# A change to a kernel

A Trainium2 kernel in raw Bass. Each change is traced through the code before it is run; then its result is given, and at the end why.

## The inputs

From the reference program:

~~~python
D_MODEL = 1024
BATCH = 1
SEQ = 256
DEPTH = 1
D_MIX = D_MODEL
D_ATT = D_MIX // 2
ATT_HEAD_DIM = 64
ATT_HEADS = D_ATT // ATT_HEAD_DIM
D_MLSTM = D_MIX - D_ATT
MLSTM_HEADS = 4
MLSTM_HEAD_DIM = D_MLSTM // MLSTM_HEADS
IN_WIDTH = 3 * D_ATT + 4 * D_MLSTM + 2 * MLSTM_HEADS
MOBA_BLOCK = 256
MOBA_TOPK = 3
MOBA_Q_CHUNK = 32
ROPE_THETA = 10000.0
MLSTM_CHUNK = 128
CONV_WIDTH = 4
N_GROUPS = 4
EXPERTS_PER_GROUP = 8
N_EXPERTS = N_GROUPS * EXPERTS_PER_GROUP
TOP_K_EXPERTS = 2
D_EXPERT = 512
MOE_BLOCK_ROWS = 256
NORM_EPS = 1e-6
NEG_INF = -1e30
DEPTH_2 = 2
N_MIXERS = 2
GRID_W = 64
Q_BLOCK = 128
EPS = 1e-6
A_HEAD_DIM = 64
A_N_HEADS = D_MODEL // (2 * A_HEAD_DIM)
A_ROT = A_HEAD_DIM // 4
ROPE_THETA_1D = 500000.0
B_HEAD_DIM = 128
B_N_HEADS = D_MODEL // B_HEAD_DIM
B_N_KV = max(1, B_N_HEADS // 4)
B_GROUP = B_N_HEADS // B_N_KV
ROPE_THETA_AXIAL = 10000.0
D_FF = -(-8 * D_MODEL // (3 * 256)) * 256
N_A_LAYERS = (DEPTH_2 + 1) // 2
N_B_LAYERS = DEPTH_2 // 2
def setup_inputs(seed=0):
    out = dict(first_inputs(seed))
    for name, value in second_inputs(seed + 1).items():
        if name != "x":
            out[name + "_2"] = value
    return out
def setup_inputs(seed=0):
    import zlib
    import numpy as np
    out = dict(_drawn_inputs(seed))
    spreads = {}
    factors = {'norm1_g': 8.0,
     'conv_b': 8.0,
     'attn_out_g': 8.0,
     'mlstm_out_g': 8.0,
     'norm2_g': 5.324,
     'b_rg': 8.0,
     'b_re': 8.0,
     'norm_f_g': 2.743,
     'ada_b_2': 3.591,
     'norm1_g_2': 8.0,
     'norm2_g_2': 7.206,
     'a_lam_k1_2': 4.352,
     'a_lam_q2_2': 64.0,
     'a_lam_k2_2': 200.0,
     'a_subln_g_2': 8.0,
     'b_qnorm_g_2': 8.0,
     'b_knorm_g_2': 8.0,
     'final_g_2': 7.179}
    for name, (base, spread) in spreads.items():
        noise = np.random.default_rng([zlib.crc32(name.encode()), seed]).standard_normal(out[name].shape)
        drawn = base * np.exp(spread * noise) if base else spread * noise
        out[name] = jnp.asarray(drawn.astype(out[name].dtype))
    for name, factor in factors.items():
        out[name] = (out[name] * factor).astype(out[name].dtype)
    return out
~~~

## The kernel

This version passes the check below. Parts that the changes do not touch are left out, as marked.

~~~python
import numpy as np
import concourse.bass as bass
from concourse import mybir
from contextlib import ExitStack
F32 = mybir.dt.float32
F32R = mybir.dt.float32r
I32 = mybir.dt.int32
U32 = mybir.dt.uint32
ALU = mybir.AluOpType
ACT = mybir.ActivationFunctionType
AX = mybir.AxisListType
D = 1024
NK = 8
EPS = 1e-6
RING = 4
NSP = 4
WB = 4096
WORK = 24448
# ... lines 19 to 34 left out
CN = C_NF + 8
R_BR, R_LAM, R_QN, R_KN = 0, 40, 296, 424
RN = 552
U_ADA, U_IN, U_OUT, U_AQKV, U_AWO, U_BQKV, U_BWO, U_FIN, U_FOUT = 0, 36, 43, 45, 51, 53, 56, 58, 80
K_ID, K_ONE = 0, 128
K_M3, K_MT, K_U, K_BD, K_HS, K_IO = 256, 640, 768, 896, 1024, 1536
K_INV, K_CA, K_SA, K_CRC, K_SRC = 1568, 1632, 1664, 1696, 1952
# ... lines 42 to 68 left out
    src = np.concatenate([-np.sin(ar), np.sin(ar), -np.sin(ac), np.sin(ac)], 1)
# ... lines 70 to 76 left out
class Rec:
    def __init__(self, sem, step, marked=False):
        self.sem, self.step, self.marked, self.value = sem, step, marked, 0
class Queue:
    def __init__(self, eng, sem, gsem):
        self.eng, self.sems, self.g = eng, (sem, gsem), 0
        self.ops = []
        self.cur = self.ops
    def wait(self, recs):
# ... lines 86 to 93 left out
    def dma(self, sem, out, in_, after=()):
        self.wait(after)
        r = Rec(sem, 16, True)
        self.cur.append(("op", self.eng.dma_start, (out, in_), {}, r))
        return r
def count(ops, at):
    for o in ops:
        if o[0] == "op" and o[4].marked:
            r = o[4]
            at[r.sem.name] = at.get(r.sem.name, 0) + r.step
            r.value = at[r.sem.name]
        elif o[0] == "if":
            count(o[3], at)
def emit(q, ops, seen):
    for o in ops:
        if o[0] == "wait":
            r = o[1]
            if seen.get(r.sem.name, 0) < r.value:
                q.eng.wait_ge(r.sem, r.value)
                seen[r.sem.name] = r.value
        elif o[0] == "op":
            ins = o[1](*o[2], **o[3])
            if o[4].marked:
                ins.then_inc(o[4].sem, o[4].step)
# ... lines 118 to 122 left out
class Banks:
# ... lines 124 to 126 left out
    def take(self):
        i, recs = self.free.pop(0)
        return i, self.b[i], recs
    def give(self, i, recs):
        self.free.append((i, list(recs)))
def program(nc, t, dbg=None):
    vt, sc, te, sy, gp = nc.vector, nc.scalar, nc.tensor, nc.sync, nc.gpsimd
    ctx = ExitStack()
    with ctx:
        def sb(name, shape, dt=F32):
            return ctx.enter_context(nc.sbuf_tensor(name, shape, dt))
        def sem(name):
            return ctx.enter_context(nc.semaphore(name))
        V = Queue(vt, sem("v_done"), sem("v_guard"))
        A = Queue(sc, sem("a_done"), sem("a_guard"))
        T = Queue(te, sem("t_done"), sem("t_guard"))
        S = Queue(sy, sem("s_done"), sem("s_guard"))
        G = Queue(gp, sem("g_done"), sem("g_guard"))
        QS = [V, A, T, S]
        ring = sb("ring", [128, RING, UNIT])
        ringsem = [sem(f"ring{i}") for i in range(RING + 4)]
        x = sb("x", [128, NK, 256])
        rows = sb("rows", [128, RN])
        cols = sb("cols", [128, CN])
# ... lines 151 to 157 stand in the diff
        csb = sb("csb", [128, 2, NK, 32])
        small = sb("small", [128, 760])
        bg = sb("bg", [4, 2])
        posi = sb("posi", [128, 2], I32)
        idx = sb("idx", [128, 2, 8], U32)
        idg = sb("idg", [128, 2, 8], U32)
        nreg = sb("nreg", [1, 2], I32)
        with nc.sbuf_tensor("mem", [128, WB + WORK], F32) as mem:
            pass
        memr = sb("memr", [128, WB + WORK], F32R)
        sp = memr[:, 0:WB].rearrange("p (z a n) -> p z a n", z=NSP, a=2)
        xT = x[:, :, :]
        PB = Banks([ctx.enter_context(nc.psum_tensor(f"ps{i}", [128, 512], F32)) for i in range(8)])
        ident = cst[:, K_ID:K_ID + 128]
        off = [0]
        def sm(n):
            o = off[0]
            off[0] += n
            assert off[0] <= 760, off[0]
            return small[:, o:o + n]
        def shaped(v, shape):
            if len(shape) == 2:
                v = v.rearrange("p (a b) -> p a b", a=shape[0])
            if len(shape) == 3:
                v = v.rearrange("p (a b c) -> p a b c", a=shape[0], b=shape[1])
            return v
        def span(o, *shape):
            n = int(np.prod(shape))
            assert o + n <= WORK
            return shaped(mem[:, WB + o:WB + o + n], shape)
        def region(o, n=8):
            return shaped(memr[:, WB + o:WB + o + 256 * n], (n, 256))
        def bc(ap, shape, axis):
# ... lines 191 to 199 stand in the diff
            S.dma(s_ld2, rows[:, :], t["rows"].partition_broadcast(128))
            S.dma(s_ld2, w40[:, :, :], t["w40"])
            S.dma(s_ld2, wgt[:, :, :], t["wgt"].rearrange("p (k n) -> p k n", k=8))
            S.dma(s_ld2, bg[:, :], t["bg"])
            return S.dma(s_ld2, posi[:, :], t["pos"])
        units = []
        dense = {}
        def packed(n, split):
# ... lines 208 to 211 left out
        def mixed(*seq):
            for u, n in seq:
                packed(u, whole[:n])
        ada = lambda i, n: (U_ADA + 12 * i + n, 0)
        mixed(ada(0, 0), ada(0, 2), (U_IN + 3, 8), ada(0, 1), ada(0, 3), (U_IN + 4, 8), ada(0, 4), (U_IN + 6, 8), ada(0, 5),
              (U_IN + 5, 8), ada(0, 6), (U_IN, 8), ada(0, 7), (U_IN + 1, 8), (U_IN + 2, 8), ada(0, 8), ada(1, 0), (U_OUT, 8),
              ada(0, 9), ada(1, 1), (U_OUT + 1, 8), ada(0, 10), ada(0, 11), ada(1, 2), ada(1, 3))
        for e in range(32):
# ... lines 220 to 234 stand in the diff
        def load_unit(slot, after):
            n = state["load"]
            if n >= len(units) or (slot >= RING and n >= moe_last):
                return
            state["load"] += 1
            state["recs"][n] = S.dma(ringsem[slot], slots[slot][:, 0:units[n].shape[1]], units[n], after=after)
# ... lines 241 to 245 left out
        def unit(view):
# ... lines 247 to 252 left out
            return v, state["recs"][n]
        def release(rec):
            slot = state["slot"][in_use.pop(0)]
            state["last"][slot] = rec
            load_unit(slot, [rec])
        in_use = []
        slabs = [(n, j) for n in sorted(dense) for j in dense[n]]
        st = {"made": 0, "used": 0, "hold": False}
# ... lines 261 to 268 stand in the diff
                z = st["made"] % NSP
                st["made"] += 1
                src = slots[state["slot"][n]][:, 512 * j:512 * j + 512]
                r = A(sc.activation, sp[:, z, 0, :], src, ACT.Copy, after=[state["recs"][n]] + sp_free[z])
                sp_rec[z] = V(vt.tensor_tensor, sp[:, z, 1, :], src, sp[:, z, 0, :], ALU.subtract, after=[r])
                if j == dense[n][-1]:
                    load_unit(state["slot"][n], [sp_rec[z]])
        def slab():
            stage()
            assert st["made"] > st["used"]
            z = st["used"] % NSP
            return (sp[:, z, 0, :], sp[:, z, 1, :]), sp_rec[z], z
        def slab_done(z, rec):
            sp_free[z] = [rec]
            st["used"] += 1
            stage()
            for g in list(side):
                if next(g, StopIteration) is StopIteration:
# ... lines 287 to 294 stand in the diff
        def use_tables(name):
            if tables[0] != name:
                tables[0] = name
                A(sc.preload_act_table_set, name)
        LOG_EXP, SILU = "natural_log_exp_and_others", "silu_and_others"
        def rsqrt(dst, src, scale, after, tmp):
            use_tables(LOG_EXP)
            r = A(sc.activation, tmp, src, ACT.Ln, bias=EPS, scale=scale, after=after)
            return A(sc.activation, dst, tmp, ACT.Exp, scale=-0.5, after=[r])
# ... lines 304 to 321 left out
        def ada_mm(i, n):
            w, ld = unit("cols")
            src = csb[:, 0 if i == 0 else 1, :, :]
            b, ps, fr = PB.take()
            for k in range(8):
                j = k % 4
                r = mm(ps[32 * j:32 * j + 32, :], src[:, k, :], w[:, k, :], k < 4, k >= 4,
                       after=([ld, cs_r[0 if i == 0 else 1]] + fr) if k == 0 else ())
            release(r)
            ada_made.append((i, n, b, ps, r))
        def ada_copy():
            while ada_made:
                i, n, b, ps, r = ada_made.pop(0)
                z = ada_n[0] % 2
                ada_n[0] += 1
                rc = A(sc.activation, rowb[:, z, :], ps[:, :], ACT.Copy, after=[r] + rowb_free[z])
                PB.give(b, [rc])
                ada_open.append((i, n, z, rc))
        def ada_unit(i, n):
            if len(ada_open) == 2:
                ada_close()
            ada_mm(i, n)
            ada_copy()
        def ada_close(all_=False):
            while ada_open:
                i, n, z, rc = ada_open.pop(0)
                rb = rowb[:, z, :]
                b, ps, fr = PB.take()
                for c in range(4):
                    r = T(te.transpose, ps[:, 128 * c:128 * c + 128], rb[:, 128 * c:128 * c + 128], ident,
                          after=[rc, ld_c1] + fr)
                view = ps[:, :].rearrange("p (c j r) -> p c j r", c=4, j=4)[:, :, :, 0]
                rv = V(vt.tensor_reduce, mcol[:, i, 4 * n:4 * n + 4], view, AX.X, ALU.add, after=[r])
                rv = V(vt.tensor_tensor, mcol[:, i, 4 * n:4 * n + 4], mcol[:, i, 4 * n:4 * n + 4],
                       cols[:, C_ADA + 48 * i + 4 * n:C_ADA + 48 * i + 4 * n + 4], ALU.add, after=[rv])
                rowb_free[z] = [r]
                PB.give(b, [rv])
                ada_rec[(i, n)] = rv
                if not all_:
                    return
# ... lines 362 to 369 left out
        def mm3(out, a, b, start, stop, after=()):
            mm(out, a[0], b[0], start, False, after=after)
            mm(out, a[0], b[1], False, False)
            return mm(out, a[1], b[0], False, stop)
        def project(x2, x_r, evac, order=tuple(range(8))):
            bk = [PB.take(), PB.take()]
            for kk, k in enumerate(order):
                w, ld, z = slab()
                for tt in range(2):
                    s = slice(128 * tt, 128 * tt + 128)
                    r = mm3(bk[tt][1][:, :], (x2[0][:, k, s], x2[1][:, k, s]), w, kk == 0, kk == 7,
                            after=bk[tt][2] + [ld, x_r[k]])
                slab_done(z, r)
                if kk == 2:
                    ada_close(True)
            outs = []
            for tt in range(2):
                v = evac(tt, bk[tt][1], [r])
                PB.give(bk[tt][0], [v])
                outs.append(v)
            return outs, r
# ... lines 391 to 413 left out
        ones = cst[:, K_ONE:K_ONE + 128]
        sq = span(20888, 4, 256)
        uu = span(21912, 3, 256)
        rB = span(22680, 256)
        h2 = (region(0), region(2048))
        hT = span(10264, 8, 256)
        sq_free = [[] for _ in range(4)]
        uu_free = [[] for _ in range(3)]
# ... lines 422 to 446 stand in the diff
                return A(sc.activation, dst, dst, ACT.Exp, scale=-0.5, after=[r])
        def gcol_of(i, half):
            return ([C_N1, C_N1B, C_N1B + 8] if half == 0 else [C_N2, C_N2B, C_N2B + 8])[i]
        def modulate_x(i, half, rB_r, x_r, hooks={}, scale=None, plain=False, recs=None):
            held, frees = None, list(h2_free)
            recs = {} if recs is None else recs
            rB_free.clear()
            split = i == 0 and half == 0
# ... lines 455 to 459 left out
            for c in range(8):
                z = c % 3
                if c in hooks:
                    if held and c == 4:
                        low(*held)
                        held = None
# ... lines 466 to 471 left out
                r = V(vt.scalar_tensor_tensor, out=uu[:, z, :], in0=xT[:, c, :], scalar=am[:, i, half, c:c + 1],
                      in1=rB, op0=ALU.mult, op1=ALU.mult, after=[rB_r, a_r, x_r[c]] + uu_free[z])
                rB_free[:] = [r]
                if plain:
                    recs[c] = A(sc.activation, hT[:, c, :], uu[:, z, :], ACT.Identity, bias=sh, after=[r] + frees)
                    uu_free[z] = [recs[c]]
                    continue
                ra = A(sc.activation, h2[0][:, c, :], uu[:, z, :], ACT.Identity, bias=sh, after=[r] + frees)
# ... lines 480 to 485 stand in the diff
            if held:
                low(*held)
            return recs
        def fold_out(a2, a_r, ks, i, half, x_r, norm=None):
            nt, q, w, z = len(ks), 0, None, None
            out = {}
            for n in range(8):
                b, ps, fr = PB.take()
                for kk, k in enumerate(ks):
# ... lines 495 to 497 left out
                    r = mm3(ps[:, 0:256], (w[0][:, c], w[1][:, c]), (a2[0][:, k, :], a2[1][:, k, :]), kk == 0,
                            kk == nt - 1, after=fr + [ld] + a_r[k])
                    q += 1
                    if q == 8 * nt and norm:
                        st["hold"] = True
                    if kk == nt - 1:
                        out[n] = V(vt.scalar_tensor_tensor, out=xT[:, n, :], in0=ps[:, 0:256],
                                   scalar=mcol[:, i, 24 * half + 16 + n:24 * half + 17 + n], in1=xT[:, n, :],
# ... lines 506 to 512 stand in the diff
                    if q % 4 == 0:
                        slab_done(z, r)
                if n == 0:
                    ada_close(True)
            return out, r
        def turn(src, src_r, dst, after, out, waits=0, n=4, scale=1.0):
            for _ in range(waits):
                yield
            for c2 in range(0, n, 2):
                b, ps, fr = PB.take()
                for c in range(c2, c2 + 2):
                    for tt in range(2):
                        r = T(te.transpose, ps[:, 256 * (c - c2) + 128 * tt:256 * (c - c2) + 128 * tt + 128],
                              src[:, tt, 128 * c:128 * c + 128], ident, after=fr + list(src_r))
                p3 = ps[:, :].rearrange("p (a b) -> p a b", a=2)
                if c2 % 4 or scale != 1.0:
                    v = A(sc.activation, dst[:, c2:c2 + 2, :], p3, ACT.Copy, scale=scale, after=[r] + list(after))
                else:
                    v = V(vt.tensor_copy, dst[:, c2:c2 + 2, :], p3, after=[r] + list(after))
                PB.give(b, [v])
                out.append(v)
                yield
        def paced(g, gaps):
            for k in gaps:
                for _ in range(k):
                    yield
                next(g, None)
                yield
        def chain(*gens):
            for g in gens:
                for _ in g:
                    yield
        def drain():
            while side:
# ... lines 547 to 565 stand in the diff
        c2_ = (region(13336), region(15384))
        qst, kst = span(13336, 2, 512), span(15384, 2, 512)
        cc, ssn = span(17432, 2, 64), span(17560, 2, 64)
        rw = span(17688, 8, 256)[0:4]
        kmt, stt, nbt, qW = (span(19736 + 512 * j, 4, 128) for j in range(4))
        EMb, dd = span(21784, 512), span(22296, 512)
        mb_ = span(22808, 2, 512)
# ... lines 573 to 575 left out
        h2_r = {}
# ... lines 577 to 587 left out
        def rope_tables():
# ... lines 589 to 616 left out
        def conv_copy(u, bk, r):
            outs = []
            for m2 in range(2):
                b, ps, _ = bk[m2]
                c0 = 4 * u + 2 * m2
                outs.append(A(sc.activation, cT[:, c0:c0 + 2, 3:259], ps[:, :].rearrange("p (m n) -> p m n", m=2),
                              ACT.Copy, after=[r]))
                PB.give(b, [outs[-1]])
            return outs
        def conv(u, copies):
            prev = None
            for c in range(4 * u, 4 * u + 4):
                wc = cols[:, C_CW + 4 * c:C_CW + 4 * c + 4]
                r = V(vt.tensor_scalar, qmT[:, c, :], cT[:, c, 0:256], wc[:, 0:1], cols[:, C_CB + c:C_CB + c + 1],
                      ALU.mult, ALU.add, after=[copies[c % 4 // 2], pad])
                r = V(vt.scalar_tensor_tensor, out=qmT[:, c, :], in0=cT[:, c, 1:257], scalar=wc[:, 1:2],
                      in1=qmT[:, c, :], op0=ALU.mult, op1=ALU.add, after=[r])
                yield
                for j in (2, 3):
                    r = V(vt.scalar_tensor_tensor, out=qmT[:, c, :], in0=cT[:, c, j:j + 256], scalar=wc[:, j:j + 1],
                          in1=qmT[:, c, :], op0=ALU.mult, op1=ALU.add, after=[r])
                yield
                if c % 2:
                    s = qmT[:, c - 1:c + 1, :]
                    conv_r[c] = conv_r[c - 1] = silu(s, s, [prev, r])
                prev = r
        IG, FP, T1, T2, CU, UU, MM, EM = range(8)
# ... lines 644 to 672 stand in the diff
            r = A(sc.activation, rw[:, T1, :], rw[:, T1, :], ACT.Ln, bias=1.0, scale=1.0, after=[r])
            yield
            r = V(vt.scalar_tensor_tensor, out=rw[:, T2, :], in0=rw[:, FP, :], scalar=0.0, in1=rw[:, T1, :],
                  op0=ALU.min, op1=ALU.subtract, after=[r])
            yield
            for c in range(2):
                s = slice(128 * c, 128 * c + 128)
                rc = V(vt.tensor_tensor_scan, rw[:, CU, s], cst[0:4, K_ONE:K_ONE + 128], rw[:, T2, s], 0.0, ALU.mult,
# ... lines 681 to 698 left out
        Eb, tm = span(4096, 2, 4, 128), span(5120, 2, 4, 128)
        heads4 = lambda v: v.rearrange("p (h n) -> p h n", h=4)
# ... lines 701 to 708 left out
        def mlstm():
# ... lines 710 to 739 left out
            for c in range(2):
# ... lines 741 to 764 left out
                dr = V(vt.scalar_tensor_tensor, out=dd, in0=ps[:, :], scalar=-1.0, in1=EMb, op0=ALU.mult, op1=ALU.max,
                       after=[r, er] + done)
                dr = V(vt.tensor_tensor, dd, ps[:, :], dd, ALU.max, after=[dr])
                PB.give(b, [dr])
                yield
                b, ps, fr = PB.take()
                for h in range(4):
                    r = mm(ps[:, 128 * h:128 * h + 128], vm[:, c, 128 * h:128 * h + 128], Eb[:, c, h, :], True, c == 0,
                           after=fr + [sv] + vm_r)
                    if c:
# ... lines 775 to 793 stand in the diff
                r = V(vt.tensor_tensor, c2_[1][:, 4:8, s], kmt, c2_[0][:, 4:8, s], ALU.subtract, after=[r])
                done = [r]
                for k in range(4, 8):
                    c_r[k].append(r)
                yield
        esum = sm(16).rearrange("p (h t) -> p h t", h=8)
        nmx = sm(16).rearrange("p (h t) -> p h t", h=8)
        sS, eS, eT, oB = span(17688, 2, 384), span(18456, 3, 384), span(19608, 2, 384), span(20376, 2, 256)
        qt_r, kt_r, va_r = [], [], []
        parts = ((0, 128), (128, 384))
        def attention_first():
# ... lines 805 to 850 left out
            def finish(ch):
# ... lines 852 to 863 left out
                ra = A(sc.activation, c2_[0][:, ch, :], uu[:, u, :], ACT.Copy, after=[r])
# ... lines 865 to 879 left out
        for _ in conv_step:
            pass
        copies = conv_copy(0, *conv_out)
        jobs = []
        def work():
            while jobs:
                g, n = jobs[0]
                for _ in range(n):
                    if next(g, StopIteration) is StopIteration:
# ... lines 889 to 899 stand in the diff
            o = omT[:, 2 * j:2 * j + 2, :]
            use_tables(SILU)
            ra = A(sc.activation, o, bk[j][1][:, :].rearrange("p (m n) -> p m n", m=2), ACT.Tanh, scale=0.5, after=[r])
            PB.give(bk[j][0], [ra])
            om_r.append(V(vt.tensor_scalar, o, o, 0.5, 0.5, ALU.mult, ALU.add, after=[ra]))
        ada_unit(0, 5)
        vm_r += project(h2, h2_r, lambda tt, ps, dep: A(sc.activation, vm[:, tt, :], ps[:, :], ACT.Copy, after=dep))[0]
        ada_unit(0, 6)
# ... lines 908 to 913 left out
        def rope_unit(store, dst, recs, scale):
            rec = []
            def ev(tt, ps, dep):
                X = ps[:, :].rearrange("p (h a n) -> p h a n", h=8, a=2)
# ... lines 918 to 926 left out
            last = project(h2, h2_r, ev)[1]
            side.append(turn(store, rec, dst, [], recs, 2, 4, scale))
            return last
        rope_fr = [[], []]
        rope_unit(qst, qT, qt_r, 0.125)
        ada_unit(0, 7)
        rope_unit(kst, kT, kt_r, 1.0)
# ... lines 934 to 945 stand in the diff
        for _ in at_:
            pass
        ada_close(True)
        ada_unit(0, 9)
        ada_unit(1, 1)
        nm = Norm()
        x_r, last = fold_out(c2_, c_r, (0, 1, 2, 3), 0, 0, wo1, nm)
        load_unit(RING + 1, [last])
# ... lines 954 to 971 left out
        free_a = [last]
        lg = sm(80).rearrange("p (t n) -> p t n", t=2)
        b, ps, fr = PB.take()
# ... lines 975 to 982 left out
        for tt in range(2):
# ... lines 984 to 1001 left out
        for tt in range(2):
# ... lines 1003 to 1012 left out
        for tt in range(2):
# ... lines 1014 to 1024 left out
        b, ps, fr = PB.take()
# ... lines 1026 to 1053 left out
        r2 = V(vt.tensor_scalar, extra, ps[:, 64:96], 32.5, None, ALU.is_gt)
# ... lines 1055 to 1059 left out
        r2 = V(vt.tensor_reduce, ntot, extra, AX.X, ALU.add, after=[r2])
# ... lines 1061 to 1147 left out
        r2 = V(vt.tensor_scalar, sc8[:, 16:18], pp, 1.0, None, ALU.add, after=[rp])
        r2 = V(vt.reciprocal, sc8[:, 16:18], sc8[:, 16:18], after=[r2])
        r2 = V(vt.tensor_tensor, ww[:, :, 0], sc8[:, 16:18], gw, ALU.mult, after=[r2, gw_r])
        ww_r = V(vt.tensor_tensor, ww[:, :, 1], ww[:, :, 0], pp, ALU.mult, after=[r2])
        for tt in range(2):
# ... lines 1153 to 1235 left out
        for gg in range(4):
            guard(4 * gg)
            if gg == 0:
# ... lines 1239 to 1260 left out
                S.wait([eidi_r])
# ... lines 1262 to 1271 left out
            for q in range(4):
# ... lines 1273 to 1277 left out
                for wname in ("w1", "w3"):
                    for half in range(2):
                        src = ("dyn", wname, half)
                        ld = Rec(s_ext, 16, True)
                        S.wait(hx_free)
# ... lines 1283 to 1294 left out
                for half in range(2):
                    ld = Rec(s_ext, 16, True)
                    S.wait(hx_free)
# ... lines 1298 to 1313 left out
        jb, fr = base_free.pop(0)
        join_t = mm(PB.b[jb][:, 0:32], ident, ident[:, 0:32], True, True, after=fr + [join_v, join_a])
        PB.free = [(i, r_ + [join_v, join_a]) for i, r_ in base_free] + [(jb, [])]
        joined = [join_v, join_a, join_t]
        for fr in xgT_free + Y_free + h_free + hTe_free + SwT_free + [Sw_free]:
# ... lines 1319 to 1328 left out
        sqX = span(8192, 8, 256)
        rB2 = span(18976, 256)
        x1_r, x_r2, sq_r = {}, {}, {}
        b, ps, fr = PB.take()
        for n in range(8):
# ... lines 1334 to 1340 left out
            r = mm(ps[:, 0:256], NF[:, n, :], sqX[:, n, :], n == 0, n == 7, after=fr + [sq_r[n], nf_r])
        nf_last = r
        ada_mm(1, 4)
        r = A(sc.activation, rB, ps[:, 0:256], ACT.Ln, bias=EPS * EPS, scale=1.0 / D, after=[r])
        PB.give(b, [r])
        rB_r = A(sc.activation, rB, rB, ACT.Exp, scale=-0.5, after=[r])
        h2_r = modulate_x(1, 0, rB_r, x1_r, {3: ada_copy}, scale=am1_r)
        r = A(sc.activation, lam[:, 0:2], lam[:, 0:2], ACT.Exp, after=[lam_in])
# ... lines 1349 to 1359 stand in the diff
            yield
            for n in range(8):
                x_r[n] = V(vt.scalar_tensor_tensor, out=xT[:, n, :], in0=xT[:, n, :], scalar=cols[:, C_NF + n:C_NF + n + 1],
                           in1=rB2, op0=ALU.mult, op1=ALU.mult, after=[r, x1_r[n]])
                yield
        act2 = (region(4096, 22), region(9728, 22))
        c2_ = (region(16448), region(18496))
        gtmp = span(15360, 4, 256)
        x_r = {}
        stat = [sm(64), sm(64)]
        for i in (1, 2):
            nps = 2 if i == 1 else 1
            if i == 1:
                vb, qT, kT = span(4096, 2, 1024), span(6144, 8, 256), span(8192, 8, 256)
# ... lines 1374 to 1376 left out
            else:
                kvb, qst1 = span(4096, 2, 512), [span(5120, 2, 512), span(6144, 2, 512)]
                qT, kT = span(7168, 8, 256), span(9216, 2, 256)
                nrs = span(9728, 2, 2, 512)
                e2, e2T = span(11776, 4, 1, 256), span(12800, 2, 2, 256)
            qt_r, kt_r, v_r = {}, {}, {}
# ... lines 1383 to 1490 left out
            if i == 1:
                def qk_unit(dst, slot, scale, tag, g, after):
                    store = qst[slot]
                    rec = []
                    def ev(tt, ps, dep):
                        d = store[:, tt, :]
                        r = A(sc.activation, d, ps[:, :], ACT.Copy, scale=scale, after=dep + list(after))
                        X = d.rearrange("p (h n) -> p h n", h=8)[:, :, 0:16]
                        tm = span(22936 + 256 * tt, 2, 128)
                        ma = tm[:, 0, :].rearrange("p (h n) -> p h n", h=8)
                        mb = tm[:, 1, :].rearrange("p (h n) -> p h n", h=8)
                        r0 = V(vt.tensor_tensor, ma, X, bc(cst[:, K_CA + 16 * tt:K_CA + 16 * tt + 16], [128, 8, 16], 1),
# ... lines 1503 to 1510 left out
                    _, last = project(h2, h2_r, ev)
                    out = []
                    tag[g] = out
                    side.append(turn(store, rec, dst[:, 4 * g:4 * g + 4, :], free_a, out, 2))
                    return last
                def v_unit(g):
                    v_r[g], last = project(h2, h2_r, lambda tt, ps, dep: A(
                        sc.activation, vb[:, tt, 512 * g:512 * g + 512], ps[:, :], ACT.Copy, after=dep + free_a))
                    return last
                rope_fr = [[nf_last], [nf_last]]
# ... lines 1521 to 1528 stand in the diff
                side.append(paced(at_, [1] * 8))
                qk_unit(qT, 2, 0.125, qt_r, 1, free_a)
                ada_unit(2, 2)
                qk_unit(kT, 0, 1.0, kt_r, 1, qt_r[0])
                ada_unit(2, 3)
                side.append(paced(at_, [4, 0, 0, 0]))
                h2_last = v_unit(1)
                drain()
# ... lines 1537 to 1540 left out
            else:
                qr2, kr2 = [[], []], []
                nr_fr = [list(free_a), list(free_a)]
                nsc = [0]
                def norm_rope(buf, nh, qk_, after, tt, out):
                    j = nsc[0]
                    nsc[0] += 1
                    n = 128 * nh
                    s1, w4 = nrs[:, j % 2, 0, 0:n], nrs[:, j % 2, 1, 0:n]
                    s_, l_, r_ = (stat[1][:, 32 + 16 * (j % 2) + 4 * m:32 + 16 * (j % 2) + 4 * m + nh] for m in range(3))
                    f = lambda v: v.rearrange("p (h n) -> p h n", n=128)
# ... lines 1552 to 1567 stand in the diff
                def chain(*gens):
                    for g in gens:
                        for _ in g:
                            yield
# ... lines 1572 to 1609 stand in the diff
            drain()
            for _ in at_:
                pass
            ada_close(True)
            ada_unit(*((1, 11) if i == 1 else (2, 9)))
            nm = Norm()
            x_r, c_last = fold_out(c2_, c_r, (4, 5, 6, 7), i, 0, wo1, nm)
            ada_close(True)
# ... lines 1618 to 1621 left out
            h2_r = modulate_x(i, 1, rB_r, x_r, {3: ada_copy})
# ... lines 1623 to 1625 left out
            for n in range(11):
                bk, ff_last = project_T(h2, h2_r, 128, 256)
                for m in range(2):
                    f = 2 * n + m
                    z = f % 4
                    b, ps, _ = bk[m]
# ... lines 1632 to 1671 left out
        S.wait(fo[-1:])
# ... lines 1673 to 1694 left out
    src = t[name][bass.ds(e, 1), :, 2048 * half:2048 * half + 2048].rearrange("a p n -> p (a n)")
# ... lines 1696 to 1737 left out
        "wgt": tile_rows(i["w_in"][0][:, 3584:3592]),
# ... lines 1739 to 1756 left out
~~~

## The check

Each version is built for the chip and then run in the instruction-level simulator with its race detector on. The run must end, and the outputs must be finite and agree with the reference within bounds. A version can fail by a data race, a semaphore race, a deadlock, NaN or inf, wrong values, a read of memory that it has not written, or a refusal by the build. The simulator fills memory that was never written with NaN and refuses most reads of bytes that still belong to an earlier tile. The race detector takes semaphore waits and drains, with what follows from them, as order. Queue order serves between TensorE's matmuls and transposes, except in the row-tile case below; on another engine it does not order a compute instruction's write after an earlier compute instruction's read, whatever the distance. It also counts as data races, when nothing orders them, two engines on one PSUM bank and 32-partition quadrant, reads included; two matmuls from different row tiles of one tiling mode into one bank and quadrant; and two Pool instructions in which different Q7 cores both read or both write the same 16 partitions, the cores being counted from each operand's start partition. A wait on an engine's compute instruction covers its earlier compute instructions. Most reads of SBUF or PSUM bytes last written under another tensor's name are refused, padding included.

## Change 1, to the kernel above

~~~diff
--- before.py
+++ after.py
@@ -151,7 +151,6 @@
         cst = sb("cst", [128, KN])
         w40 = sb("w40", [128, NK, 40])
         wgt = sb("wgt", [128, NK, 8])
-        wgs = sb("wgs", [128, 2, NK, 8], F32R)
         mcol = sb("mcol", [128, 3, 48])
         am = sb("am", [128, 3, 2, 8])
         rowb = sb("rowb", [128, 2, 512])
@@ -191,9 +190,10 @@
             return ap.unsqueeze(axis).to_broadcast(shape)
         s_ext = sem("s_ext")
         s_out = sem("s_out")
-        ld_cols = S.dma(sem("s_cols"), cols[:, :], t["cols"])
-        ld_c1 = S.dma(sem("s_c1"), cst[:, 0:256], t["cst1"])
-        ld_x = A.dma(sem("s_x"), x[:, :, :], t["x"])
+        ld_cols = A.dma(sem("s_cols"), cols[:, :], t["cols"])
+        ld_c1 = A.dma(sem("s_c1"), cst[:, 0:256], t["cst1"])
+        s_x = [sem("s_x0"), sem("s_x1")]
+        ld_x = [S.dma(s_x[j], x[:, 4 * j:4 * j + 4, :], t["x"][:, 4 * j:4 * j + 4, :]) for j in range(2)]
         s_ld2 = sem("s_ld2")
         def late_loads():
             S.dma(s_ld2, cst[:, 256:KN], t["cst2"])
@@ -220,15 +220,15 @@
             for name in ("w1", "w3", "w2"):
                 units.append(t[name][e])
         moe_last = len(units)
-        mixed((U_AQKV, 8), ada(1, 4), ada(1, 5), ada(1, 6), (U_AQKV + 2, 8), ada(1, 7), (U_AQKV + 4, 8), ada(1, 8), (U_AQKV + 1, 8), ada(2, 2),
-              (U_AQKV + 3, 8), ada(2, 3), (U_AQKV + 5, 8), ada(1, 9),
-              ada(1, 10), (U_AWO, 8), ada(1, 11), (U_AWO + 1, 8), ada(2, 0), ada(2, 1))
+        mixed((U_AQKV, 8), ada(1, 4), (U_AQKV + 2, 8), ada(1, 5), (U_AQKV + 4, 8), ada(1, 6), ada(1, 7),
+              (U_AQKV + 1, 8), ada(1, 8), (U_AQKV + 3, 8), ada(2, 2), (U_AQKV + 5, 8), ada(2, 3),
+              (U_AWO, 8), ada(1, 9), ada(1, 10), (U_AWO + 1, 8), ada(1, 11), ada(2, 0), ada(2, 1))
         for i in range(2):
             mixed(*[(U_FIN + 11 * i + n, 8) for n in range(11)],
                   *[(U_FOUT + 6 * i + n, 8 if n < 5 else 4) for n in range(6)])
             if i == 0:
-                mixed(ada(2, 4), ada(2, 5), (U_BQKV + 2, 8), (U_BQKV, 8), (U_BQKV + 1, 8), ada(2, 6), ada(2, 7), ada(2, 8),
-                      (U_BWO, 8), ada(2, 9), (U_BWO + 1, 8), ada(2, 10), ada(2, 11))
+                mixed(ada(2, 4), ada(2, 5), (U_BQKV, 8), (U_BQKV + 2, 8), (U_BQKV + 1, 8), (U_BWO, 8), ada(2, 6), ada(2, 7),
+                      ada(2, 8), (U_BWO + 1, 8), ada(2, 9), ada(2, 10), ada(2, 11))
         state = {"load": 0, "use": 0, "recs": {}, "slot": {}, "last": {}}
         slots = [ring[:, i, :] for i in range(RING)] + [mem[:, WB:WB + UNIT], mem[:, 0:WB]] + [
             mem[:, WB + o:WB + o + UNIT] for o in (4096, 14360)]
@@ -261,8 +261,9 @@
         sp_free = [[] for _ in range(NSP)]
         sp_rec = [None] * NSP
         side = []
-        def stage():
-            while not st["hold"] and st["made"] < len(slabs) and st["made"] < st["used"] + NSP:
+        def stage(most=NSP):
+            most += st["made"]
+            while not st["hold"] and st["made"] < min(len(slabs), most) and st["made"] < st["used"] + NSP:
                 n, j = slabs[st["made"]]
                 if n not in state["recs"]:
                     return
@@ -287,8 +288,6 @@
                     side.remove(g)
         for slot in range(RING):
             load_unit(slot, [])
-        ld_late = late_loads()
-        ld_cst = ld_rows = ld_late
         def mm(out, lhsT, rhs, start, stop, after=(), **kw):
             return T(te.matmul, out, lhsT, rhs, start=start, stop=stop, after=after, **kw)
         tables = [None]
@@ -422,25 +421,45 @@
         rB_free = []
         h2_free = []
         class Norm:
+            last = 7
             def __init__(self, lhs=None):
                 self.b, self.ps, self.fr = PB.take()
                 self.lhs = lhs or (lambda n: ones)
                 self.todo, self.n = [], 0
+                self.held, self.acc, self.first = None, None, True
             def square(self, c, src, recs, n=1):
                 z = c % 4
                 r = A(sc.activation, sq[:, z:z + n, :], src, ACT.Square,
                       after=list(recs) + sq_free[z] + (sq_free[z + 1] if n == 2 else []))
                 self.todo += [(sq[:, z + j, :], sq_free[z + j], r) for j in range(n)]
+            def add(self, c, src, recs):
+                z = 3 if c == 0 else c % 3
+                r = A(sc.activation, sq[:, z, :], src, ACT.Square, after=list(recs) + sq_free[z])
+                if c == 0:
+                    self.acc = r
+                    return
+                self.flush()
+                self.held = (z, r)
+            def flush(self):
+                if self.held:
+                    z, r = self.held
+                    self.acc = V(vt.tensor_tensor, sq[:, 3, :], sq[:, 3, :], sq[:, z, :], ALU.add, after=[r, self.acc])
+                    sq_free[z] = [self.acc]
+                    self.held = None
+            def pair(self):
+                z, r = self.held
+                self.todo = [(sq[:, 3, :], sq_free[3], self.acc), (sq[:, z, :], sq_free[z], r)]
+                self.n, self.last = 0, 1
             def fold(self, after=()):
                 src, free, r = self.todo.pop(0)
-                self.r = mm(self.ps[:, 0:256], self.lhs(self.n), src, self.n == 0, self.n == 7,
+                self.r = mm(self.ps[:, 0:256], self.lhs(self.n), src, self.n == 0, self.n == self.last,
                             after=[r, ld_c1] + list(after) + (self.fr if self.n == 0 else []))
                 free[:] = [self.r]
                 self.n += 1
             def close(self, dst=rB, free=rB_free, eps=EPS):
                 while self.todo:
                     self.fold()
-                assert self.n == 8
+                assert self.n == self.last + 1
                 use_tables(LOG_EXP)
                 r = A(sc.activation, dst, self.ps[:, 0:256], ACT.Ln, bias=eps, scale=1.0 / D, after=[self.r] + free)
                 PB.give(self.b, [r])
@@ -480,6 +499,8 @@
                 if held:
                     low(*held)
                 held = (c, z, sh, ra)
+                if split and 0 < c < 4:
+                    stage(1)
                 if c == 1 and not split:
                     st["hold"] = False
                     stage()
@@ -506,7 +527,12 @@
                                    op0=ALU.mult, op1=ALU.add,
                                    after=[r, x_r[n], ada_rec[(i, 6 * half + 4 + n // 4)]])
                         PB.give(b, [out[n]])
-                        if norm:
+                        if norm and nt > 8:
+                            norm.add(n, xT[:, n, :], [out[n]])
+                            if n == 7:
+                                norm.pair()
+                                norm.fold()
+                        elif norm:
                             norm.square(n, xT[:, n, :], [out[n]])
                             if n:
                                 norm.fold()
@@ -547,19 +573,20 @@
                 for g in list(side):
                     if next(g, StopIteration) is StopIteration:
                         side.remove(g)
-        x_r = {c: ld_x for c in range(8)}
+        x_r = {c: ld_x[c // 4] for c in range(8)}
         nm = Norm()
-        ada_mm(0, 0)
-        ada_copy()
         for c2 in range(0, 8, 2):
-            nm.square(c2, xT[:, c2:c2 + 2, :], [ld_x], 2)
+            nm.square(c2, xT[:, c2:c2 + 2, :], [ld_x[c2 // 4]], 2)
             if c2:
                 nm.fold()
                 nm.fold()
         rB_r = nm.close()
+        ada_mm(0, 0)
+        ada_copy()
         ada_mm(0, 2)
         ada_copy()
         ada_close(True)
+        ld_cst = ld_rows = late_loads()
         cT, qmT = span(4096, 8, 259), span(6168, 8, 256)
         vm, omT = span(8216, 2, 512), span(9240, 4, 256)
         qT, kT, va = span(10264, 4, 256), span(11288, 4, 256), span(12312, 2, 512)
@@ -644,29 +671,28 @@
         WP = WI = T1
         m1 = sm(1)[0:4, :]
         nml = sm(1)[0:4, :]
-        gtok = sm(16).rearrange("p (t n) -> p t n", t=2)
+        wg2 = [shaped(memr[:, WB + 12312 + 288 * j:WB + 12600 + 288 * j], (8, 36)) for j in range(2)]
+        wg_r = []
         gr_ = {}
+        def gate_weights():
+            r0 = [V(vt.tensor_scalar, w, bc(cst[:, K_ONE:K_ONE + 36], [128, 8, 36], 1), 0.0, None, ALU.mult, after=[ld_c1])
+                  for w in wg2]
+            for j in range(2):
+                d = slice(32 * j, 32 * j + 4)
+                r = A(sc.activation, wg2[0][:, :, d], wgt[:, :, 4 * j:4 * j + 4], ACT.Copy, after=r0 + [ld_rows])
+                wg_r.append(V(vt.tensor_tensor, wg2[1][:, :, d], wgt[:, :, 4 * j:4 * j + 4], wg2[0][:, :, d], ALU.subtract,
+                              after=[r]))
         def gates():
-            r = A(sc.activation, wgs[:, 0, :, :], wgt[:, :, :], ACT.Copy, after=[ld_rows])
-            wr = V(vt.tensor_tensor, wgs[:, 1, :, :], wgt[:, :, :], wgs[:, 0, :, :], ALU.subtract, after=[r])
             b, ps, fr = PB.take()
-            for tt in range(2):
-                s = slice(128 * tt, 128 * tt + 128)
-                for k in range(8):
-                    r = mm3(ps[:, 8 * tt:8 * tt + 8], (h2[0][:, k, s], h2[1][:, k, s]), (wgs[:, 0, k, :], wgs[:, 1, k, :]),
-                            k == 0, k == 7, after=fr + [wr, h2_r[k]])
-            rg = V(vt.tensor_copy, gtok, ps[:, 0:16].rearrange("p (t n) -> p t n", t=2), after=[r])
-            PB.give(b, [rg])
-            return rg
-        def gate_rows(rg):
-            b, ps, fr = PB.take()
-            for g in range(2):
-                for tt in range(2):
-                    r = T(te.transpose, ps[0:4, 256 * g + 128 * tt:256 * g + 128 * tt + 128], gtok[:, tt, 4 * g:4 * g + 4],
-                          ident, after=fr + [rg])
+            for k in range(8):
+                r = mm3(ps[0:36, 0:256], (wg2[0][:, k, :], wg2[1][:, k, :]), (h2[0][:, k, :], h2[1][:, k, :]),
+                        k == 0, k == 7, after=fr + wg_r + [h2_r[k]])
+            return b, ps, r
+        def gate_rows(b, ps, r):
             r1 = V(vt.tensor_scalar, rw[:, IG, :], ps[0:4, 0:256], bg[:, 0:1], None, ALU.add, after=[r, ld_rows])
-            r2 = V(vt.tensor_scalar, rw[:, FP, :], ps[0:4, 256:512], bg[:, 1:2], None, ALU.add)
+            r2 = V(vt.tensor_copy, rw[:, FP, :], ps[32:36, 0:256])
             PB.give(b, [r1, r2])
+            r2 = V(vt.tensor_scalar, rw[:, FP, :], rw[:, FP, :], bg[:, 1:2], None, ALU.add, after=[r2])
             r = V(vt.tensor_scalar, rw[:, T1, :], rw[:, FP, :], -1.0, None, ALU.mult, after=[r2])
             r = V(vt.tensor_tensor, rw[:, T1, :], rw[:, T1, :], rw[:, FP, :], ALU.max, after=[r])
             r = A(sc.activation, rw[:, T1, :], rw[:, T1, :], ACT.Exp, scale=-1.0, after=[r])
@@ -775,19 +801,21 @@
                         r = mm(ps[:, 128 * h:128 * h + 128], stt[:, h, :], qW[:, h, :], False, True, after=[qw_r] + sn)
                 if c:
                     load_unit(RING + 2, [r])
-                dr = V(vt.reciprocal, dd, dd, after=[dr])
-                hr = V(vt.tensor_tensor, kmt, heads4(ps[:, :]), heads4(dd), ALU.mult, after=[dr, r] + done)
-                PB.give(b, [hr])
-                yield
-                r = A(sc.activation, dd, kmt.rearrange("p h n -> p (h n)"), ACT.Square, after=[hr])
-                b, ps, fr = PB.take()
-                r = mm(ps[:, :], ones, dd, True, True, after=fr + [r])
-                yield
-                r = A(sc.activation, EMb, ps[:, :], ACT.Ln, bias=EPS, scale=1.0 / 128, after=[r, dr])
-                PB.give(b, [r])
+                nr = A(sc.activation, tm[:, c, :, :], heads4(ps[:, :]), ACT.Copy, after=[r])
+                PB.give(b, [nr])
+                sr = A(sc.activation, kmt, tm[:, c, :, :], ACT.Square, after=[nr] + done)
+                dr = A(sc.activation, dd, dd, ACT.Square, scale=float(EPS ** 0.5), after=[dr])
+                yield
+                b, ps, fr = PB.take()
+                r = mm(ps[:, :], ones, kmt.rearrange("p h n -> p (h n)"), True, True, after=fr + [sr])
+                yield
+                dr = V(vt.scalar_tensor_tensor, out=dd, in0=ps[:, :], scalar=1.0 / 128, in1=dd, op0=ALU.mult, op1=ALU.add,
+                       after=[r, dr])
+                PB.give(b, [dr])
+                r = A(sc.activation, EMb, dd, ACT.Ln, after=[dr])
                 r = A(sc.activation, EMb, EMb, ACT.Exp, scale=-0.5, after=[r])
                 yield
-                r = V(vt.tensor_tensor, kmt, kmt, heads4(EMb), ALU.mult, after=[r])
+                r = V(vt.tensor_tensor, kmt, tm[:, c, :, :], heads4(EMb), ALU.mult, after=[r])
                 rs = [V(vt.scalar_tensor_tensor, out=kmt[:, h, :], in0=kmt[:, h, :], scalar=cols[:, C_MG + h:C_MG + h + 1],
                         in1=omT[:, h, s], op0=ALU.mult, op1=ALU.mult, after=[r] + om_r) for h in range(4)]
                 r = A(sc.activation, c2_[0][:, 4:8, s], kmt, ACT.Copy, after=rs)
@@ -889,11 +917,14 @@
                         jobs.pop(0)
                         break
                 yield
-        rg = gates()
-        jobs += [(gate_rows(rg), 2), (rope_tables(), 3), (conv(0, copies), 1)]
+        gate_weights()
+        jobs += [(conv(0, copies), 1)]
         side.append(work())
         bk, r = project_T(h2, h2_r, 256, 128)
-        jobs.append((conv(1, conv_copy(1, bk, r)), 1))
+        copies = conv_copy(1, bk, r)
+        jobs += [(gate_rows(*gates()), 2), (rope_tables(), 3), (conv(1, copies), 1)]
+        if not side:
+            side.append(work())
         ada_unit(0, 4)
         bk, r = project_T(h2, h2_r, 256, 128)
         for j in range(2):
@@ -934,12 +965,13 @@
         vr, h_last = project(h2, h2_r, lambda tt, ps, dep: A(sc.activation, va[:, tt, :], ps[:, :], ACT.Copy, after=dep))
         va_r += vr
         load_unit(RING, [h_last])
-        ada_unit(0, 8)
-        ada_unit(1, 0)
         drain()
         at_ = attention_first()
-        for _ in range(3):
-            next(at_)
+        next(at_)
+        ada_unit(0, 8)
+        next(at_)
+        ada_unit(1, 0)
+        next(at_)
         side.append(paced(at_, [0] * 8))
         wo1, _ = fold_out(c2_, c_r, (4, 5, 6, 7), 0, 0, x_r)
         drain()
@@ -1349,11 +1381,15 @@
         lam_r = V(vt.scalar_tensor_tensor, out=lam[:, 2:3], in0=lam[:, 1:2], scalar=-LAM_INIT, in1=lam[:, 0:1],
                   op0=ALU.add, op1=ALU.subtract, after=[r])
         def second_norm():
-            for _ in range(4):
-                yield
+            yield
+            r = nf_last
+            for n in range(2, 8):
+                r = V(vt.tensor_tensor, sqX[:, n % 2, :], sqX[:, n % 2, :], sqX[:, n, :], ALU.add, after=[r, sq_r[n]])
+                if n % 2:
+                    yield
             b, ps, fr = PB.take()
-            for n in range(8):
-                r = mm(ps[:, 0:256], ones, sqX[:, n, :], n == 0, n == 7, after=fr + [sq_r[n]])
+            for n in range(2):
+                r = mm(ps[:, 0:256], ones, sqX[:, n, :], n == 0, n == 1, after=fr + [r])
             r = A(sc.activation, rB2, ps[:, 0:256], ACT.Ln, bias=EPS, scale=1.0 / D, after=[r, nf_last])
             PB.give(b, [r])
             r = A(sc.activation, rB2, rB2, ACT.Exp, scale=-0.5, after=[r])
@@ -1521,8 +1557,8 @@
                 side.append(second_norm())
                 qk_unit(qT, 0, 0.125, qt_r, 0, free_a)
                 ada_unit(1, 5)
+                qk_unit(kT, 1, 1.0, kt_r, 0, free_a)
                 ada_unit(1, 6)
-                qk_unit(kT, 1, 1.0, kt_r, 0, free_a)
                 ada_unit(1, 7)
                 v_unit(0)
                 ada_unit(1, 8)
@@ -1552,16 +1588,17 @@
                     g = lambda v: v.rearrange("p (h b a n) -> p h b a n", b=2, a=2, n=32)
                     tab = lambda m: rtab[:, qk_, tt, m, :]
                     sn = tab(1).rearrange("p (b a n) -> p b a n", b=2, a=2)
-                    ra = A(sc.activation, s1, buf, ACT.Square, after=list(after) + nr_fr[j % 2])
+                    ra = [A(sc.activation, f(s1)[:, h, :], f(buf)[:, h, :], ACT.Square, accum_out=s_[:, h:h + 1],
+                            after=list(after) + nr_fr[j % 2]) for h in range(nh)]
+                    rb = rsqrt(r_, s_, 1.0 / 128, ra, l_)
                     r1 = [V(vt.tensor_tensor, g(w4)[:, :, :, a, :], g(buf)[:, :, :, 1 - a, :],
                             bc(sn[:, :, a, :], [128, nh, 2, 32], 1), ALU.mult, after=list(after) + rtab_r + nr_fr[j % 2])
                           for a in range(2)]
                     yield
-                    ra = V(vt.tensor_reduce, s_, f(s1), AX.X, ALU.add, after=[ra])
-                    rb = rsqrt(r_, s_, 1.0 / 128, [ra], l_)
-                    r2 = V(vt.tensor_tensor, f(s1), f(buf), bc(tab(0), [128, nh, 128], 1), ALU.mult, after=[ra])
+                    r2 = V(vt.tensor_tensor, f(s1), f(buf), bc(tab(0), [128, nh, 128], 1), ALU.mult, after=ra)
                     yield
                     r1 = V(vt.tensor_tensor, s1, s1, w4, ALU.add, after=r1 + [r2])
+                    yield
                     r1 = V(vt.tensor_tensor, f(buf), f(s1), bc(r_, [128, nh, 128], 2), ALU.mult, after=[r1, rb])
                     nr_fr[j % 2] = [r1]
                     out.append(r1)
@@ -1572,38 +1609,44 @@
                 def kv_ev(tt, ps, dep):
                     r = A(sc.activation, kvb[:, tt, :], ps[:, :], ACT.Copy, after=dep + free_a)
                     v_r.setdefault(0, []).append(r)
-                    side.append(norm_rope(kvb[:, tt, 0:256], 2, 1, [r], tt, kr2))
+                    later.append(norm_rope(kvb[:, tt, 0:256], 2, 1, [r], tt, kr2))
                     return r
-                late = []
+                later = []
                 def q_ev(g):
                     def ev(tt, ps, dep):
                         r = A(sc.activation, qst1[g][:, tt, :], ps[:, :], ACT.Copy, after=dep + free_a)
-                        (late if g else side).append(norm_rope(qst1[g][:, tt, :], 4, 0, [r], tt, qr2[g]))
+                        later.append(norm_rope(qst1[g][:, tt, :], 4, 0, [r], tt, qr2[g]))
                         return r
                     return ev
-                project(h2, h2_r, kv_ev)
-                v_r[1] = v_r[0]
+                def queue(*gens):
+                    side.append(chain(*gens))
                 kt_r[0] = kt_r[1] = []
                 qt_r[0], qt_r[1] = [], []
                 project(h2, h2_r, q_ev(0))
-                side.append(turn(kvb, kr2, kT, free_a, kt_r[0], 5, 2))
+                queue(*later)
+                later.clear()
+                project(h2, h2_r, kv_ev)
+                v_r[1] = v_r[0]
+                drain()
+                k_steps = [later.pop(0) for _ in range(2)]
+                queue(turn(qst1[0], qr2[0], qT[:, 0:4, :], free_a, qt_r[0]))
+                queue(*k_steps, turn(kvb, kr2, kT, free_a, kt_r[0], 0, 2))
                 _, h2_last = project(h2, h2_r, q_ev(1))
+                ada_mm(2, 6)
                 drain()
-                ada_unit(2, 6)
-                ada_unit(2, 7)
-                for _ in turn(qst1[0], qr2[0], qT[:, 0:4, :], free_a, qt_r[0]):
-                    pass
+                ada_copy()
+                ada_close(True)
+                last_q = chain(*later)
                 for s_ in range(12):
                     if s_ == 8:
-                        for _ in chain(*late):
+                        for _ in last_q:
                             pass
                         for _ in turn(qst1[1], qr2[1], qT[:, 4:8, :], free_a, qt_r[1]):
                             pass
                     next(at_)
-                    for g in late:
-                        next(g, None)
-                    if s_ == 2:
-                        ada_unit(2, 8)
+                    next(last_q, None)
+                    if s_ in (1, 4):
+                        ada_unit(2, 7 if s_ == 1 else 8)
                 side.append(paced(at_, [0] * 8))
             h2_free = [h2_last]
             wo1, _ = fold_out(c2_, c_r, (0, 1, 2, 3), i, 0, x_r)
~~~

### Trace

1. Hunks in the diff's order. `wgs` goes. `cols` and `cst1` loads move to queue A; `x` loads on S as two halves on two semaphores. Unit orders change in three `mixed` calls. `stage` gains a limit `most`. `late_loads()` moves later. `Norm` gains `add`, `flush`, `pair`, `last`, on `sq` slots 0 to 3. `modulate_x` calls `stage(1)` for c 1 to 3 of the first norm. `fold_out` uses `norm.add` when nt > 8. `ada_mm(0, 0)` moves after `nm.close()`. Gates use `wg2` at 12312 and 12600 and output rows 0:36. The mLSTM normaliser is rewritten with `tm`, `kmt`, `dd`, `EMb`. Job and `ada_unit` orders change. `second_norm` adds squares in `sqX`. Layer 1 swaps `ada_unit(1, 6)` with the first kT unit. `norm_rope` uses `accum_out`. Layer 2 reorders kv and q work.

2. Loads. `ld_x[c // 4]` is used for `x_r[c]`, and `nm.square(c2, ..., [ld_x[c2 // 4]], 2)` covers chunks c2 and c2+1, which lie in one half for c2 = 0, 2, 4, 6. Each half has its own semaphore, so 16 means that half has landed. `late_loads` issues five DMAs on `s_ld2` and returns the last record, whose value is the total of 80, so waiting for it covers all five. Moving it after `ada_close(True)` matters only to readers of `ld_cst` and `ld_rows`; the visible ones come later. This closes.

3. `Norm.add` with nt = 22. c = 0: z = 3, `acc` is the square. c = 1: z = 1, held. c = 2: z = 2, then `flush` adds slot 1 into slot 3 after `[r, self.acc]` and sets `sq_free[1]`. c = 3: z = 0. c = 4: z = 1, whose square waits on `sq_free[1]`, the add issued at c = 2. c = 7: z = 1, waiting on the add of chunk 4 issued at c = 5; `flush` adds chunk 6. `pair` leaves slot 3 and slot 1 in `todo`, with n = 0 and last = 1. One `fold` starts the group, `close` folds the second with stop, and n = 2 equals last + 1. The sum holds eight squares. It is right with `lhs` equal to `ones`; the nt = 22 caller's constructor is in left-out lines.

4. Gate weights. Who writes the pads of `wg2`? `tensor_scalar` multiplies ones by 0.0 over all 8 × 36 columns of both halves, under `memr`; ACT then fills d = 0:4 and 32:36 after both memsets, and the subtract follows ACT. The matmuls wait on `wg_r`. The bytes are 12312 to 12888, inside `va`, which starts at 12312 after `hT` ends at 10264 + 2048. `va` is written later after a projection matmul that follows the gate matmuls on TensorE, so that write is ordered. `ps[32:36, 0:256]` to `rw` at partition 0 has one input, starting on a quadrant edge. `r2` follows `r1`'s wait on TensorE. Closed.

5. The mLSTM tail. The context lines are `if c:` and `load_unit(RING + 2, [r])`, and the next new line is `nr = A(sc.activation, tm[:, c, :, :], heads4(ps[:, :]), ACT.Copy, after=[r])`. Where do `tm` and that slot lie? `Eb, tm = span(4096, 2, 4, 128), span(5120, 2, 4, 128)` puts `tm` at work columns 5120 to 6144, with c = 0 at 5120:5632 and c = 1 at 5632:6144. `slots` has four ring entries; entry 4 is `mem[:, WB:WB + UNIT]`, entry 5 is `mem[:, 0:WB]`, and entries 6 and 7 start at work columns 4096 and 14360. RING + 2 is 6, so the slot is work columns 4096 up to 4096 + UNIT. UNIT's line is left out, but one expert matrix of 1024 × 512 is 4096 columns per partition, and slot 5 has exactly 4096. Even a half-size unit of 2048 columns would reach 6144. The slot therefore covers `tm[:, 1]`.

6. Is the DMA held behind the use of `tm`? First trip, c = 0: no load is issued, and `tm[:, 0]` is written by ACT, squared into `kmt`, and read by VectorE in `V(vt.tensor_tensor, kmt, tm[:, c, :, :], heads4(EMb), ...)`. Last trip, c = 1: `load_unit(6, [r])` issues `S.dma(..., after=[r])`, where r is the last value or state matmul. That wait suited the old code, whose last read of the slot's bytes was the matmul's read of `Eb`; afterwards it worked in `kmt`, `dd` and `EMb`, at 19736 and above. Now `nr` also waits for r only. The DMA on the sync queue and ACT's write of `tm[:, 1]` both start once r completes, and neither waits for the other.

7. Does the load possibly return early? `load_unit` returns only if n reaches `len(units)`, or `moe_last` for a slot at or above RING. The list before `moe_last` ends with 96 expert units, and layer 0's mixer has not yet finished, so n is far below `moe_last`. The DMA is issued. ACT's Square of `tm[:, 1]` and VectorE's multiply, two yields later, are also unordered against it. The Trainium skill says that engines run in parallel and meet only through semaphores. Could an earlier `tm` be another buffer? The 4-D index `tm[:, c, :, :]` fits the printed `tm`; a rebinding would have to sit in left-out lines.

8. Other places. `second_norm`: the first add waits for `nf_last`, so TensorE's reads of `sqX` are done; later ones chain through r. The ones-matmul comes at the fifth `next`, as before, within the first projection's eight slabs, ahead of the transposes into `kT`, which shares 8192. In `dd`, ScalarE squares EPS^0.5·dd after `dr`, and VectorE adds var after both; dividing by rsqrt(var + eps·dd²) is the same algebra as before. `norm_rope`: each head's Square accumulates into its own `s_` column, and `rsqrt` waits on all of them. Layer 2's `k_steps` pops two kv generators before the q1 projection appends its own, and `turn` with `kr2` comes behind them in the chain.

9. Weighing. Steps 2, 3, 4 and 8 show no fault in printed lines. Steps 5 to 7 show a prefetch DMA and the new `tm[:, 1]` accesses over the same bytes with only the common predecessor r between them, on every schedule. Values would also be spoiled when weights land before the reads, but the detector meets the unordered pair first. The forecast is a data race between the slot 6 DMA and ScalarE's `tm` copy.

Verdict before the run: it fails with a data race (chance of passing: 5 in 100).

### Result

The version failed with a data race.

~~~text
RaceCondition: Single-core race (core 0)
WRITE(mem) without proper synchronization with prior op WRITE(mem) that updates ring6 to 16, but this WRITE only waited on ring6 >= 0. The prior op is SDMA packets on HWDGE queue of SP (qSPDynamicHW) engines 0,1,2,3,4,5,6,7,8,9,10,11,12,13,14,15 (#26 on engine 0).
Prior Instruction I-93 :  SP DMACopy wait:S[t_done]>=93 out=[dt.float32@mem_set+8192:[[28544, 128], [1, 4096]]] in=[dt.float32@in_wpk_set+4718592:[[4096, 128], [1, 4096]]] queue=qSPDynamicHW mode=Copy oob_is_err=True cce_op=AluOpType.bypass single_packet=False ant_dge_precooked=True  update:S[ring6]+=16
Current Instruction I-4301 : ACT Activation wait:S[t_done]>=93 out=[dt.float32@mem_set+9728:[[28544, 128], [1, 512]]] in=[dt.float32@ps2_set:[[512, 128], [1, 512]], 0, 1, 0] func=ActivationFunctionType.Copy  update:S[a_done]++1
~~~

## Trying a fix

Steps 5 to 7 found it. I-93 is the `ring6` DMA at `mem` column 8192 (4096 + 4096), 4096 wide; I-4301 is `nr` at 9728 (4096 + 5632), `tm[:, 1]`. Both wait only for `t_done` 93. Keeping the values in `kmt` and squares in `EMb` leaves slot 6 alone.

~~~diff
--- before.py
+++ after.py
@@ -802,11 +802,11 @@
                 if c:
                     load_unit(RING + 2, [r])
-                nr = A(sc.activation, tm[:, c, :, :], heads4(ps[:, :]), ACT.Copy, after=[r])
+                nr = A(sc.activation, kmt, heads4(ps[:, :]), ACT.Copy, after=[dr, r] + done)
                 PB.give(b, [nr])
-                sr = A(sc.activation, kmt, tm[:, c, :, :], ACT.Square, after=[nr] + done)
+                sr = A(sc.activation, heads4(EMb), kmt, ACT.Square, after=[nr, dr])
                 dr = A(sc.activation, dd, dd, ACT.Square, scale=float(EPS ** 0.5), after=[dr])
                 yield
                 b, ps, fr = PB.take()
-                r = mm(ps[:, :], ones, kmt.rearrange("p h n -> p (h n)"), True, True, after=fr + [sr])
+                r = mm(ps[:, :], ones, EMb, True, True, after=fr + [sr])
                 yield
                 dr = V(vt.scalar_tensor_tensor, out=dd, in0=ps[:, :], scalar=1.0 / 128, in1=dd, op0=ALU.mult, op1=ALU.add,
@@ -816,5 +816,5 @@
                 r = A(sc.activation, EMb, EMb, ACT.Exp, scale=-0.5, after=[r])
                 yield
-                r = V(vt.tensor_tensor, kmt, tm[:, c, :, :], heads4(EMb), ALU.mult, after=[r])
+                r = V(vt.tensor_tensor, kmt, kmt, heads4(EMb), ALU.mult, after=[r])
                 rs = [V(vt.scalar_tensor_tensor, out=kmt[:, h, :], in0=kmt[:, h, :], scalar=cols[:, C_MG + h:C_MG + h + 1],
                         in1=omT[:, h, s], op0=ALU.mult, op1=ALU.mult, after=[r] + om_r) for h in range(4)]
~~~

The tail no longer touches `tm`, so the DMA needs no further wait and the unit order stays. `nr` takes the waits that the old `kmt` write had. `EMb` is free after `dr`; `Ln` overwrites it only after a `dr` that waits for the ones-matmul. The algebra is unchanged. The main risk is a later fault, in the norms or layer 2, that this race hid. Chance of passing: 77 in 100.

The patched version passed the check.

The run confirms that the message's pair is gone and that no second fault stood behind it; the patched version was not run on a chip. The patch cures the fault: the prefetch keeps its place and the tail leaves the slot. The copy that frees the PSUM bank now also waits for `dr` and `done`. The `dr` wait on `nr` was not tested alone.

## Why change 1 failed

The deciding rule is the overview in the Trainium skill: engines run in parallel and synchronise only through semaphores. Before the change the last printed use of the slot's bytes was the matmul's read of `Eb`, so the DMA's wait for r covered it, and the tail worked outside the slot. On a chip the same two writes would be exposed as well (not run): either the prefetched weights or the normaliser's input could be overwritten.

The trace in hindsight. Steps 5 to 7 decided it; the message confirms the load's 4096 columns, which step 5 had to infer because UNIT's line is left out.

False steps, none of which changes the outcome:
- Step 1, "three `mixed` calls": two change.
- Step 2, "five DMAs" and "80": `late_loads` issues six, `cst`, `rows`, `w40`, `wgt`, `bg` and `posi`, which make 96.
- Step 7, "two yields later": three yields stand between the Square and the multiply.
- Step 8, "dividing by rsqrt": the code multiplies.

Step 7's "far below `moe_last`" was an estimate; I-93 shows that the load was issued. Its doubt about a rebound `tm` is settled by offset 9728. The patched version passes, which agrees with steps 2, 3, 4 and 8 finding no other fault.

To carry over. When a change moves scratch into an older buffer after a prefetch has been issued, compare the buffer's columns with the prefetch slot's, and, where they overlap, check that the DMA's wait covers the new last access.
